# Transformer layer: three-branch attention, cross-attention to memory, and gated feed-forward

A Trainium2 kernel in Tile, and a series of changes to it. Each change is traced through the code, then its result is given.

The kernel runs three sublayers over 512 tokens of width 2048, keeping most activations transposed with features on the partitions. Most weights arrive by DMA into a ring of raw tiles, and the Scalar and Vector engines split each into a high and a low part, so that `mm3` forms a product from three matmuls accumulated in PSUM. `rstd` sums squares, takes an inverse root and spreads it over all partitions with a matmul against `ones`, which fills `rb`. `attention` handles one group of four heads and one block of 128 queries per call: it writes negated scores for the compressed, selected and windowed branches into `pr`, applies exp, scales by gate and sum, transposes block by block and accumulates into `po`. Semaphores derived from the tile accesses order the engines, and the slot counts of each tag limit how far work runs ahead.

## The inputs

The reference program's inputs, by name, type and shape:

~~~text
x: float32 [1, 512, 2048]
mem: float32 [1, 256, 2048]
rel_bias: float32 [16, 32]
ln_mix_pre: float32 [1, 2048]
ln_mix_post: float32 [1, 2048]
ln_x_pre: float32 [1, 2048]
ln_x_post: float32 [1, 2048]
ln_mem: float32 [1, 2048]
ln_ffn_pre: float32 [1, 2048]
ln_ffn_post: float32 [1, 2048]
w_in: float32 [1, 2048, 7728]
cmp_pe: float32 [1, 2, 32, 64]
cmp_w1: float32 [1, 2, 2048, 128]
cmp_w2: float32 [1, 2, 128, 64]
w_pool: float32 [1, 4, 256, 256]
pool_scale: float32 [1, 1024]
w_br_attn: float32 [1, 1024, 2048]
w_br_pool: float32 [1, 1024, 2048]
w_mix_out: float32 [1, 2048, 2048]
w_xq: float32 [1, 2048, 512]
w_xkv: float32 [1, 2048, 1024]
w_xo: float32 [1, 512, 2048]
w_gate: float32 [1, 2048, 5632]
w_up: float32 [1, 2048, 5632]
w_down: float32 [1, 5632, 2048]
~~~

## The kernel

This version passes the check below. Parts that the changes do not touch are left out, as marked.

~~~python
import math
from contextlib import ExitStack
import numpy as np
import concourse.bass as bass
import concourse.tile as tile
from concourse import mybir
F32 = mybir.dt.float32
FR = mybir.dt.float32r
I32 = mybir.dt.int32
AF = mybir.ActivationFunctionType
ALU = mybir.AluOpType
AX = mybir.AxisListType
PSUM = bass.MemoryType.PSUM
DRAM = bass.MemoryType.DRAM
P = 128
S = 512
D = 2048
KD = D // P
HEADS, GROUPS, HPG, HD = 16, 4, 4, 64
NCMP = 31
NMEM = 256
XH = 4
FF = 5632
NF = FF // P
NEG = 1e30
WINDOWS = (2, 4, 8, 16)
GAINS = ("ln_mix_pre", "ln_mix_post", "ln_x_pre", "ln_x_post", "ln_mem", "ln_ffn_pre", "ln_ffn_post")
class Net:
    def __init__(self, ctx, tc, a):
# ... lines 30 to 32 left out
        self.const = ctx.enter_context(tc.tile_pool(name="const", bufs=1))
        self.wp = ctx.enter_context(tc.tile_pool(name="wp", bufs=1))
        self.tp = ctx.enter_context(tc.tile_pool(name="tp", bufs=2))
        self.ps = ctx.enter_context(tc.tile_pool(name="ps", bufs=1, space=PSUM))
        self.dr = ctx.enter_context(tc.tile_pool(name="dr", bufs=1, space=DRAM))
        c = self.const
        right = ctx.enter_context(tc.tile_pool(name="rpad", bufs=1, side="right"))
        nc.vector.memset(right.tile([P, 8], F32, name="rpad"), 0.0)
        self.gains = c.tile([P, len(GAINS), KD], F32, name="gains")
        nc.gpsimd.dma_start(self.gains, a["gains"])
        self.ident = c.tile([P, P], F32, name="ident")
        nc.gpsimd.dma_start(self.ident, a["c_ident"])
        self.ones = c.tile([P, P], F32, name="ones")
        nc.vector.memset(self.ones, -1.0)
        self.oneD = c.tile([P, 1], F32, name="oneD")
        nc.vector.memset(self.oneD, 1.0 / D)
    def ring(self, name, dtype, n):
        if name not in self.rings:
            self.rings[name] = [[self.wp.tile([P, 1024], dtype, name=f"{name}{i}") for i in range(n)], 0]
        r = self.rings[name]
        r[1] += 1
        return r[0][(r[1] - 1) % n]
    def wtiles(self):
        return self.ring("wraw", F32, 4), self.ring("whi", FR, 3), self.ring("wlo", FR, 3)
    def psum(self, tag, shape=(P, 512)):
        bufs = dict(G=2, S=3, T=2, O=1)[tag]
        return self.ps.tile(list(shape), F32, name="ps" + tag, tag=tag, bufs=bufs)
    def last(self, *engines):
        traced = self.nc.cur_bb.bb.instructions
        return [next(i for i in reversed(traced) if i.engine == e.engine) for e in engines]
    def behind(self, last):
        ctx = ExitStack()
        for i in last:
            ctx.enter_context(self.tc.issue_after(i))
        return ctx
    def spill(self, name, n):
        return [self.dr.tile([P, S], F32, name=f"{name}{i}") for i in range(n)]
    def gain(self, name, k):
        i = GAINS.index(name)
        return self.gains[:, i, k:k + 1]
    def split(self, hi, lo, x, scale=None):
        nc = self.nc
        if scale is None:
            nc.scalar.copy(hi, x)
            nc.vector.tensor_tensor(lo, x, hi.bitcast(F32), op=ALU.subtract)
        else:
            nc.scalar.activation(hi, x, AF.Copy, scale=scale)
            nc.vector.scalar_tensor_tensor(lo, x, scale, hi.bitcast(F32), op0=ALU.mult, op1=ALU.subtract)
    def weight(self, src):
        n = src.shape[1]
        raw, hi, lo = self.wtiles()
        with self.tc.high_priority(AHEAD):
            self.nc.sync.dma_start(raw[:, :n], src)
            self.split(hi[:, :n], lo[:, :n], raw[:, :n])
        return hi, lo
    def mm3(self, ps, lh, ll, rh, rl, start, stop):
        mm = self.nc.tensor.matmul
        mm(ps, lh, rh, start=start, stop=False)
        mm(ps, lh, rl, start=False, stop=False)
        mm(ps, ll, rh, start=False, stop=stop)
    def gemm(self, ps, srcs, xs, cols=slice(0, S)):
        n = len(xs)
        k = 0
        for src in srcs:
            hi, lo = self.weight(src)
            for j in range(src.shape[1] // P):
                sl = slice(j * P, (j + 1) * P)
                xh, xl = xs[k]
                self.mm3(ps, hi[:, sl], lo[:, sl], xh[:, cols], xl[:, cols], k == 0, k == n - 1)
                k += 1
        assert k == n
    def rsqrt(self, m, nt):
        nc, sm = self.nc, self.tp
        h = sm.tile([P, nt], F32, name="rs_h", tag=f"rsh{nt}")
        nc.vector.tensor_scalar(h, m, 0.5, None, op0=ALU.mult)
        y = sm.tile([P, nt], F32, name="rs_y", tag=f"rsy{nt}")
        b = sm.tile([P, nt], F32, name="rs_b", tag=f"rsb{nt}")
        nc.vector.tensor_scalar(y.bitcast(I32), m.bitcast(I32), 1, None, op0=ALU.logical_shift_right)
        nc.vector.tensor_scalar(y.bitcast(I32), y.bitcast(I32), -1.0, float(0x5f3759df), op0=ALU.mult, op1=ALU.add)
        for _ in range(3):
            nc.vector.tensor_tensor(b, y, y, op=ALU.mult)
            nc.vector.tensor_tensor(b, b, h, op=ALU.mult)
            nc.vector.scalar_tensor_tensor(y, b, 1.5, y, op0=ALU.subtract, op1=ALU.mult)
        return y
    def inv_rms(self, ps, nt, owed):
        nc = self.nc
        m = self.tp.tile([P, nt], F32, name="rs_m", tag=f"rsm{nt}")
        if owed is None:
            nc.vector.tensor_scalar(m, ps, 1e-6, None, op0=ALU.add)
            return self.rsqrt(m, nt)
        sq = self.tp.tile([P, nt], F32, name="rs_o", tag=f"rso{nt}")
# ... lines 124 to 129 left out
    def rstd(self, stat, rb, out=None, owed=None):
        nc = self.nc
        with self.tc.high_priority(CHAIN):
            ps, nt = stat.mean(), stat.n // P
            y = self.inv_rms(ps[:, :nt], nt, owed)
            if out is not None:
                nc.vector.tensor_scalar(out, y, -1.0, None, op0=ALU.mult)
            dg = self.tp.tile([P, S], F32, name="zs", bufs=4)[:, :nt * P].rearrange("p (t q) -> p t q", q=P)
            nc.vector.tensor_tensor(dg, self.ident[:, None, :].broadcast_to([P, nt, P]),
                                    y[:, :, None].broadcast_to([P, nt, P]), op=ALU.mult)
            nc.tensor.matmul(ps[:, :nt * P], self.ones, dg.rearrange("p t q -> p (t q)"), start=True, stop=True)
            nc.scalar.copy(rb, ps[:, :nt * P])
    def rbtile(self):
        return self.const.tile([P, S], F32, name="rb", tag="rb", bufs=2)
class MeanSq:
    def __init__(self, net, pool, eng, n, name):
        self.net, self.pool, self.eng, self.n = net, pool, eng, n
        self.acc = pool.tile([P, n], F32, name=name)
        self.k = 0
    def add(self, x):
        nc = self.net.nc
        if self.k == 0:
            nc.scalar.activation(self.acc, x, AF.Square)
        else:
            sq = self.pool.tile([P, self.n], F32, name=f"sq{self.n}", bufs=3)
            nc.scalar.activation(sq, x, AF.Square)
            self.eng.tensor_tensor(self.acc, self.acc, sq, op=ALU.add)
        self.k += 1
    def mean(self):
        ps = self.net.psum("T")
        for t in range(self.n // P):
            self.net.nc.tensor.matmul(ps[:, t:t + 1], self.acc[:, t * P:(t + 1) * P], self.net.oneD,
                                      start=True, stop=True)
        return ps
def sublayer1(net):
    tc, nc, a = net.tc, net.nc, net.a
    aT = [net.dr.tile([HPG, HD, S], F32, name=f"aT{g}") for g in range(GROUPS)]
    pT = net.spill("pT", 8)
    tz = net.spill("tz", 32)
    rep = net.dr.tile([HEADS, 23, 640], F32, name="rep")
    xctx, actx, c1, c2 = ExitStack(), ExitStack(), ExitStack(), ExitStack()
    xp = xctx.enter_context(tc.tile_pool(name="xp", bufs=1, side="right"))
    at = actx.enter_context(tc.tile_pool(name="at", bufs=1))
    cp = c1.enter_context(tc.tile_pool(name="cp", bufs=1))
    xs = [(xp.tile([P, S], FR, name=f"xh{k}"), xp.tile([P, S], FR, name=f"xl{k}")) for k in range(KD)]
    vst = at.tile([P, 4, 2, GROUPS, P], FR, name="vst")
    vcs = at.tile([32, GROUPS, P], FR, name="vcs")
    gates = at.tile([P, 4, 48], F32, name="gates")
    kcT = at.tile([HD, GROUPS, 32], F32, name="kcT")
    raws = [cp.tile([P, GROUPS, 256], F32, name=f"raw{i}") for i in range(2)]
    ms = MeanSq(net, cp, nc.vector, S, "acc")
    pv = [net.psum("S") for _ in range(3)] + [net.psum("O")]
    pc = [net.psum("G") for _ in range(2)]
    for k in range(KD):
        x0 = cp.tile([P, S], F32, name="x0", bufs=3)
        with tc.high_priority(AHEAD):
            nc.sync.dma_start(x0, a["x_t"][k])
        hi, lo = net.weight(a["w_start"][k])
        xh, xl = xs[k]
        net.split(xh, xl, x0, net.gain("ln_mix_pre", k))
        ms.add(x0)
        for t in range(4):
            tk = slice(t * P, (t + 1) * P)
            net.mm3(pv[t], xh[:, tk], xl[:, tk], hi[:, 0:512], lo[:, 0:512], k == 0, k == KD - 1)
        for j in range(2):
            sl = slice(512 + j * P, 512 + (j + 1) * P)
            net.mm3(pc[j], hi[:, sl], lo[:, sl], xh, xl, k == 0, k == KD - 1)
    rb = net.rbtile()
    r = at.tile([P, 16], F32, name="rmix")[:, 0:4]
    net.rstd(ms, rb, out=r)
    def cmp_evac(ps, g):
        for i in range(2):
            src = ps[i * HD:(i + 1) * HD].rearrange("p (c e) -> p c e", e=2)
            rr = rb[i * HD:(i + 1) * HD].rearrange("p (c e) -> p c e", e=2)
            for e in range(2):
                nc.vector.tensor_tensor(raws[i][e * HD:(e + 1) * HD, g], src[:, :, e], rr[:, :, e], op=ALU.mult)
    for g in range(2):
        cmp_evac(pc[g], g)
    for t in range(4):
        src = pv[t].rearrange("p (b g d) -> p b g d", b=2, g=GROUPS)
        nc.scalar.activation(vst[:, t, :, :, 0:HD], src, AF.Copy, scale=r[:, t:t + 1])
        for b in range(2):
            nc.vector.scalar_tensor_tensor(vst[:, t, b, :, HD:P], src[:, b], r[:, t:t + 1],
                                           vst[:, t, b, :, 0:HD].bitcast(F32), op0=ALU.mult, op1=ALU.subtract)
    for g in range(2, 4):
        ps = net.psum("TG"[g - 2])
# ... lines 216 to 218 left out
    for h in range(2):
        hi, lo = net.weight(a["w_gl"][h])
        for j in range(8):
            k = h * 8 + j
            sl = slice(j * 48, j * 48 + P)
            net.mm3(ps, hi[:, sl], lo[:, sl], xs[k][0], xs[k][1], k == 0, k == KD - 1)
    gT = cp.tile([48, S], F32, name="gT")
    nc.vector.tensor_tensor(gT, ps[0:48], rb[0:48], op=ALU.mult)
    pt = net.psum("T")
    for t in range(4):
        nc.tensor.transpose(pt[:, t * 48:(t + 1) * 48], gT[:, t * P:(t + 1) * P], net.ident[0:48, 0:48])
    nc.scalar.activation(gates.rearrange("p t c -> p (t c)"), pt[:, 0:192], AF.Tanh, scale=0.5)
    nc.vector.tensor_scalar(gates, gates, 0.5, 0.5, op0=ALU.mult, op1=ALU.add)
    rmask = cp.tile([P, 48], F32, name="rmask")
    nc.gpsimd.dma_start(rmask, a["c_rmask"])
    nc.vector.tensor_tensor(gates[:, 0], gates[:, 0], rmask, op=ALU.mult)
    rel = cp.tile([HD, HEADS], F32, name="rel")
    nc.vector.memset(rel, 1.0)
    nc.gpsimd.dma_start(rel[0:32], a["rel_t"])
    oneh = cp.tile([HD, 640], F32, name="oneh")
    nc.gpsimd.dma_start(oneh, a["c_oneh"])
    vec = cp.tile([HEADS, 640], F32, name="vec")
    for c0, n in ((0, 512), (512, 128)):
        pb = net.psum("T")
        nc.tensor.matmul(pb[0:HEADS, 0:n], rel, oneh[:, c0:c0 + n], start=True, stop=True)
        nc.scalar.copy(vec[:, c0:c0 + n], pb[0:HEADS, 0:n])
    nc.gpsimd.dma_start(rep, vec[:, None, :].broadcast_to([HEADS, 23, 640]))
    hid = []
    for i in range(2):
        rh = cp.tile([P, GROUPS, 256], FR, name="rh")
        rl = cp.tile([P, GROUPS, 256], FR, name="rl")
        net.split(rh, rl, raws[i])
        pe = cp.tile([P, 16], F32, name=f"pe{i}")
        nc.gpsimd.dma_start(pe, a["cmp_pe"][i])
        ph = net.psum("O")
        pw = cp.tile([P, P], F32, name=f"pw{i}")
        for hf in range(2):
            raw, hi, lo = net.wtiles()
            nc.sync.dma_start(raw, a["cmp_w1"][i, hf])
            net.split(hi, lo, raw)
            for jj in range(4):
                j = hf * 4 + jj
                sl = slice(jj * 256, (jj + 1) * 256)
                net.mm3(ph[:, 0:256], rh[:, :, j::8], rl[:, :, j::8], hi[:, sl], lo[:, sl], j == 0, j == 7)
                for e in range(2):
                    w1 = raw[:, jj * 256 + e * P:jj * 256 + (e + 1) * P]
                    pj = pe[:, e * 8 + j:e * 8 + j + 1]
                    if j == 0 and e == 0:
                        nc.vector.tensor_scalar(pw, w1, pj, None, op0=ALU.mult)
                    else:
                        nc.vector.scalar_tensor_tensor(pw, w1, pj, pw, op0=ALU.mult, op1=ALU.add)
        pp = net.psum("T")
        nc.tensor.matmul(pp[:, 0:1], pw, net.oneD, start=True, stop=True)
        peb = cp.tile([P, 1], F32, name=f"peb{i}")
        nc.vector.tensor_scalar(peb, pp[:, 0:1], float(D), None, op0=ALU.mult)
        ab = cp.tile([P, 256], F32, name=f"ab{i}")
        nc.scalar.copy(ab, ph[:, 0:256])
        pt = net.psum("T")
        for e in range(2):
            nc.tensor.transpose(pt[:, e * P:(e + 1) * P], ab[:, e * P:(e + 1) * P], net.ident)
        hb = cp.tile([P, GROUPS, 32], F32, name=f"hb{i}")
        nc.scalar.copy(hb, pt[:, P:2 * P].rearrange("p (g c) -> p g c", c=32))
        hd = cp.tile([P, GROUPS, 32], F32, name=f"hid{i}")
        nc.vector.memset(hd, 0.0)
        nc.vector.tensor_tensor(hd[:, :, 0:NCMP], pt[:, 0:P].rearrange("p (g c) -> p g c", c=32)[:, :, 0:NCMP],
                                hb[:, :, 1:32], op=ALU.add)
        nc.scalar.activation(hd[:, :, 0:NCMP], hd[:, :, 0:NCMP], AF.Gelu_apprx_tanh, bias=peb)
        hid.append(hd)
    w2 = cp.tile([P, 2, HD], F32, name="w2")
    nc.gpsimd.dma_start(w2, a["cmp_w2"])
    pk = net.psum("T")
    nc.tensor.matmul(pk[0:HD, 0:128], w2[:, 0], hid[0].rearrange("p g n -> p (g n)"), start=True, stop=True)
    nc.scalar.copy(kcT.rearrange("p g n -> p (g n)"), pk[0:HD, 0:128])
    pk = net.psum("T")
    for g in range(GROUPS):
        nc.tensor.matmul(pk[0:32, g * HD:(g + 1) * HD], hid[1][:, g], w2[:, 1], start=True, stop=True)
    src = pk[0:32, 0:GROUPS * HD].rearrange("p (g d) -> p g d", d=HD)
    nc.scalar.copy(vcs[:, :, 0:HD], src)
    nc.vector.tensor_tensor(vcs[:, :, HD:P], src, vcs[:, :, 0:HD].bitcast(F32), op=ALU.subtract)
    c1.close()
    qp = actx.enter_context(tc.tile_pool(name="qp", bufs=1))
    def scaled(ps, factor=None):
        t = net.tp.tile([P, S], F32, name="zs", bufs=4)
        if factor is None:
            nc.vector.tensor_tensor(t, ps, rb, op=ALU.mult)
        else:
            nc.vector.scalar_tensor_tensor(t, ps, factor, rb, op0=ALU.mult, op1=ALU.mult)
        return t
    A, B = slice(0, HD), slice(HD, P)
    def q_tile(g, j):
        ps = net.psum("G")
        net.gemm(ps, a["w_qk"][g, j], xs)
        q2 = qp.tile([P, 2, S], FR, name="q2", bufs=3)
        with tc.high_priority(AHEAD):
            t = scaled(ps, -(HD ** -0.5))
            for e, (u, v) in enumerate(((A, B), (B, A))):
                nc.scalar.copy(q2[u, e], t[u])
                nc.vector.tensor_tensor(q2[v, e], t[u], q2[u, e].bitcast(F32), op=ALU.subtract)
        return q2
    def k_tile(g):
        ps = net.psum("G")
        net.gemm(ps, a["w_qk"][g, 2], xs)
        kh = qp.tile([P, 1056], FR, name="kh", bufs=2)
        kl = qp.tile([P, 1056], FR, name="kl", bufs=2)
        c = slice(0, 32)
        with tc.high_priority(AHEAD):
            t = scaled(ps)
            for u, v, cols, src in ((A, B, slice(32, 544), t[A]), (B, A, slice(544, 1056), t[B]),
                                    (A, B, c, kcT[:, g])):
                nc.scalar.copy(kh[u, cols], src)
                nc.scalar.copy(kh[v, cols], src)
                hh = kh[u, cols].bitcast(F32)
                nc.vector.tensor_tensor(kl[u, cols], src, hh, op=ALU.subtract)
                nc.vector.tensor_tensor(kl[v, cols], src, hh, op=ALU.subtract)
        return kh, kl
    def z_tile(n, tag="G"):
        ps = net.psum(tag)
        net.gemm(ps, a["w_z"][n], xs)
        with tc.high_priority(AHEAD):
            t = scaled(ps)
            nc.scalar.activation(t, t, AF.Tanh, scale=0.5)
        nc.gpsimd.dma_start(tz[n], t)
    q01 = (q_tile(0, 0), q_tile(0, 1))
    k0 = k_tile(0)
    up = c2.enter_context(tc.tile_pool(name="up", bufs=1))
    ub = [up.tile([P, 528], F32, name=f"ub{i}") for i in range(3)]
    for t in ub:
        nc.vector.memset(t[:, 0:16], 0.0)
    ic = up.tile([P, 4, 16], F32, name="ic")
    nc.gpsimd.dma_start(ic, a["c_icnt"])
    psc = up.tile([P, 16], F32, name="psc")[:, 0:8]
    nc.gpsimd.dma_start(psc, a["pool_scale"])
    def pool_mix(j):
        w = WINDOWS[j // 2]
# ... lines 353 to 361 left out
        y = net.tp.tile([P, S], F32, name="zs", bufs=4)
        nc.vector.scalar_tensor_tensor(y, cur[:, 16:], 1.0 / w, u[:, 16:], op0=ALU.mult, op1=ALU.subtract)
        e = up.tile([P, 16], F32, name="pe16")
        nc.vector.tensor_tensor(e, cur[:, 16:32], ic[:, j // 2], op=ALU.mult)
        nc.vector.tensor_tensor(y[:, 0:16], e, u[:, 16:32], op=ALU.subtract)
        yh = up.tile([P, S], FR, name="yh", bufs=3)
        yl = up.tile([P, S], FR, name="yl", bufs=3)
        net.split(yh, yl, y)
        return yh, yl
    def pool_proj(gi, ys):
        hi, lo = net.weight(a["w_pool"][gi])
        for n in range(2):
            ps = net.psum("S")
            for k in range(2):
                sl = slice((n * 2 + k) * P, (n * 2 + k + 1) * P)
                net.mm3(ps, hi[:, sl], lo[:, sl], ys[k][0], ys[k][1], k == 0, k == 1)
            o = net.tp.tile([P, S], F32, name="zs", bufs=4)
            nc.scalar.activation(o, ps, AF.Copy, scale=psc[:, 2 * gi + n:2 * gi + n + 1])
            nc.gpsimd.dma_start(pT[2 * gi + n], o)
    ys = []
    for j in range(8):
        ys.append(pool_mix(j))
        if j % 2 == 0 and j:
            pool_proj(j // 2 - 1, ys[:2])
# ... lines 386 to 389 left out
    ap = actx.enter_context(tc.tile_pool(name="ap", bufs=2))
    def load_bias(g):
        bs = []
        flat = rep.rearrange("h r c -> h (r c)")
        for hh in range(HPG):
            b = ap.tile([P, S], F32, name="bias", bufs=4)
            base = flat[4 * g + hh:4 * g + hh + 1, P - 1:P]
            src = bass.AP(tensor=base.tensor, offset=base.offset, ap=[[624, 8], [639, 16], [1, S]])
            nc.sync.dma_start(b, src)
            bs.append(b)
        return bs
    def attention(g, i, qs, kh, kl, bias):
        n = P * (i + 1)
        nn = max(256, n)
        ncv = 8 * (i + 1) - 1
        q = slice(i * P, (i + 1) * P)
        boff = (3 - i) * P
        mx = ap.tile([P, 12], F32, name="mx")
        sm = ap.tile([P, 12], F32, name="sm")
        probs = []
        pcm = net.psum("S") if i == 3 else None
        for hh in range(HPG):
            qa = qs[hh][:, q]
            pr = ap.tile([P, 1056], F32, name="pr", bufs=5)
            pw = net.psum("S")
            if i == 3:
                cm = pcm[:, hh * 32:(hh + 1) * 32]
                nc.tensor.matmul(cm, qa, kh[:, 0:32], start=True, stop=False)
                nc.tensor.matmul(cm, qa, kl[:, 0:32], start=False, stop=True)
                w0, wn = 32, S
                win = pw
            else:
                w0, wn = 0, 32 + nn
                cm = pw[:, 0:32]
                win = pw[:, 32:32 + n]
            nc.tensor.matmul(pw[:, 0:wn], qa, kh[:, w0:w0 + wn], start=True, stop=False)
            nc.tensor.matmul(pw[:, 0:wn], qa, kl[:, w0:w0 + wn], start=False, stop=True)
            pse = net.psum("S")
            nc.tensor.matmul(pse[:, 0:nn], qa, kh[:, 544:544 + nn], start=True, stop=False)
            nc.tensor.matmul(pse[:, 0:nn], qa, kl[:, 544:544 + nn], start=False, stop=True)
            b = bias[hh]
            parts = ((cm[:, 0:ncv], b[:, boff + 31:boff + n:16], pr[:, 0:ncv]),
                     (pse[:, 0:n], b[:, boff:boff + n], pr[:, 544:544 + n]),
                     (win[:, 0:n], b[:, boff:boff + n], pr[:, 32:32 + n]))
            for j, (s_, b_, o_) in enumerate(parts):
                c = hh * 3 + j
                nc.vector.tensor_tensor_reduce(out=o_, in0=s_, in1=b_, scale=1.0, scalar=3e38,
                                               op0=ALU.add, op1=ALU.min, accum_out=mx[:, c:c + 1])
            for j, (_, _, o_) in enumerate(parts):
                c = hh * 3 + j
                nc.scalar.activation(o_, o_, AF.Exp, bias=mx[:, c:c + 1], scale=-1.0, accum_out=sm[:, c:c + 1])
            probs.append(pr)
        rs = ap.tile([P, 12], F32, name="rsc")
        nc.vector.tensor_scalar(rs, sm, 1.0, None, op0=ALU.max)
        nc.vector.reciprocal(rs, rs)
        nc.vector.tensor_tensor(rs, rs, gates[:, i, 12 * g:12 * g + 12], op=ALU.mult)
        for hh in range(HPG):
            pr = probs[hh]
            for j, o_ in enumerate((pr[:, 0:ncv], pr[:, 544:544 + n], pr[:, 32:32 + n])):
                c = hh * 3 + j
                nc.vector.tensor_scalar(o_, o_, rs[:, c:c + 1], None, op0=ALU.mult)
        blocks = [(0, ncv, vcs[0:ncv, g, :])]
        for kb in range(i + 1):
            blocks.append((32 + kb * P, P, vst[:, kb, 1, g, :]))
            blocks.append((544 + kb * P, P, vst[:, kb, 0, g, :]))
        po = net.psum("O")
        for bi, (c0, w, v) in enumerate(blocks):
            pt = net.psum("T")
            for hh in range(HPG):
                nc.tensor.transpose(pt[0:w, hh * P:(hh + 1) * P], probs[hh][:, c0:c0 + w], net.ident)
            ph = ap.tile([P, S], FR, name="pth", bufs=2)
            pl = ap.tile([P, S], FR, name="ptl", bufs=2)
            net.split(ph[0:w], pl[0:w], pt[0:w])
            nc.tensor.matmul(po, v, ph[0:w], start=bi == 0, stop=False)
            nc.tensor.matmul(po, v, pl[0:w], start=False, stop=bi == len(blocks) - 1)
        t = ap.tile([HD, S], F32, name="ot", bufs=1)
        nc.scalar.copy(t, po[HD:P])
        o = ap.tile([HD, S], F32, name="oo", bufs=1)
        nc.vector.tensor_tensor(o, po[0:HD], t, op=ALU.add)
        nc.gpsimd.dma_start(aT[g][:, :, q].rearrange("h d t -> d h t"),
                            o.rearrange("d (h t) -> d h t", h=HPG))
    zs = list(range(31))
    cur = (q01, k0)
    for g in range(GROUPS):
        bias = load_bias(g)
        (qa, qb), (kh, kl) = cur
        qs = [qa[:, 0], qa[:, 1], qb[:, 0], qb[:, 1]]
        nq = []
        for i in range(4):
            attention(g, i, qs, kh, kl, bias)
            if i < 2 and g < 3:
                nq.append(q_tile(g + 1, i))
            elif i == 2 and g < 3:
                nk = k_tile(g + 1)
                z_tile(zs.pop())
            else:
                z_tile(zs.pop())
        if g < 3:
# ... lines 488 to 490 left out
    op = octx.enter_context(tc.tile_pool(name="op", bufs=1))
    def operand(src, nm):
        out = []
        for k in range(8):
            t = op.tile([P, S], F32, name="x0", bufs=3)
            nc.sync.dma_start(t, src[k])
            h = op.tile([P, S], FR, name=f"{nm}h{k}")
            l = op.tile([P, S], FR, name=f"{nm}l{k}")
            net.split(h, l, t)
            out.append((h, l))
        return out
    while len(zs) > LAST:
        z_tile(zs.pop())
    pq = operand(pT, "p")
# ... lines 505 to 508 left out
    mp = mctx.enter_context(tc.tile_pool(name="mp", bufs=1, side="right"))
    ms = [(mp.tile([P, S], FR, name=f"mh{k}"), mp.tile([P, S], FR, name=f"ml{k}")) for k in range(KD)]
    for n in range(KD):
        tb = op.tile([P, S], F32, name="tb", bufs=2)
        nc.sync.dma_start(tb, tz[16 + n])
        ta = op.tile([P, S], F32, name="ta", bufs=2)
# ... lines 515 to 517 left out
        m = net.tp.tile([P, S], F32, name="zs", bufs=4)
# ... lines 519 to 521 left out
        m2 = net.tp.tile([P, S], F32, name="zs", bufs=4)
        nc.vector.scalar_tensor_tensor(m2, ta, 1.0, ps, op0=ALU.add, op1=ALU.mult)
        nc.vector.tensor_tensor(m, m, m2, op=ALU.add)
        net.split(ms[n][0], ms[n][1], m, 0.5)
    octx.close()
    return mctx, ms
AHEAD = 1000
CHAIN = 50
LAST = 3
EARLY = 200
PAIRED = [j + i for j in range(KD // 2) for i in (0, KD // 2)]
HALVES = (slice(0, 256), slice(256, 512))
def out_tile(net, ys, stat, gain, ps, n, t, owed=False):
    y = ys[n][:, HALVES[t]]
    if owed:
        net.nc.scalar.copy(y, ps)
        stat.add(y)
    else:
        net.nc.scalar.activation(y, ps, AF.Copy, scale=gain)
        stat.add(ps)
def residual(net, pool, y, rb, res, keep, owed=None):
    nc = net.nc
    x = pool.tile([P, 256], F32, name="x0", bufs=4)
    nc.sync.dma_start(x, res)
    if owed is None:
        nc.vector.tensor_tensor(y, y, rb, op=ALU.mult)
    else:
        nc.vector.scalar_tensor_tensor(y, y, owed, rb, op0=ALU.mult, op1=ALU.mult)
    nc.vector.tensor_tensor(y, y, x, op=ALU.add)
    nc.sync.dma_start(keep, y)
def sublayer2(net, mctx, ms):
# ... lines 553 to 556 left out
    xp = xctx[0].enter_context(tc.tile_pool(name="xp2", bufs=1))
    x0 = [xp.tile([P, S], FR, name=f"x{k}") for k in range(KD)]
    xs = [[tuple(t[:, h] for h in HALVES)] for t in x0]
    yp = [yctx[i].enter_context(tc.tile_pool(name=f"yp{i}", bufs=1)) for i in range(2)]
    ys = [yp[1 - j // 4 % 2].tile([P, S], F32, name=f"y{j}") for j in range(KD)]
    nctx = ExitStack()
    km = nctx.enter_context(tc.tile_pool(name="km", bufs=1))
    rb, rbx = net.rbtile(), net.rbtile()
    rmb = km.tile([P, NMEM], F32, name="rmb")
    rm = km.tile([P, 16], F32, name="rmem")[:, 0:2]
    def mix(n, t, stat):
        ps = net.psum("G", (P, 256))
        net.gemm(ps, a["w_mix"][n], ms, HALVES[t])
        out_tile(net, ys, stat, net.gain("ln_mix_post", n), ps, n, t, t == 1)
    def mem_tile(k):
        m0 = km.tile([P, NMEM], F32, name="m0", bufs=3)
        nc.sync.dma_start(m0, a["mem_t"][k])
        return m0
    def x_input(k, t, stat):
        h = HALVES[t]
        x = ys[k][:, h]
        residual(net, km, x, rb[:, h], a["x_t"][k][:, h], x1T[k][:, h],
                 net.gain("ln_mix_post", k) if t else None)
        net.split(*xs[k][t], x, net.gain("ln_x_pre", k))
        stat.add(x)
    V = nc.vector
# ... lines 583 to 595 left out
    xp = xctx[1].enter_context(tc.tile_pool(name="xp3", bufs=1, side="right"))
    for k in range(KD):
        xs[k].append((xp.tile([P, 256], FR, name=f"xh{k}"), xp.tile([P, 256], FR, name=f"xl{k}")))
    kp = kctx.enter_context(tc.tile_pool(name="kp", bufs=1, side="right"))
    kT = [[kp.tile([P, NMEM], FR, name=f"xk{i}{h}") for i in range(2)] for h in range(XH)]
    vs = [[kp.tile([P, S], FR, name=f"xv{i}{t}") for i in range(2)] for t in range(2)]
# ... lines 602 to 604 left out
    for k in range(KD):
        mh = km.tile([P, NMEM], FR, name="mh", bufs=3)
        ml = km.tile([P, NMEM], FR, name="ml", bufs=3)
# ... lines 608 to 619 left out
    for h in range(XH):
        t = net.tp.tile([P, S], F32, name="zs", bufs=4)[:, 0:NMEM]
# ... lines 622 to 626 left out
    k2 = k2ctx.enter_context(tc.tile_pool(name="k2", bufs=1, side="right"))
    k3ctx = ExitStack()
    k3 = k3ctx.enter_context(tc.tile_pool(name="k3", bufs=1, side="right"))
    sc = P ** -0.5
    oh = [k2.tile([P, S], FR, name=f"xoh{h}") for h in range(XH)]
    ol = [k2.tile([P, S], FR, name=f"xol{h}") for h in range(XH)]
    def xq(h, split=False):
        ws = a["w_xq"][h]
        qh = k3.tile([P, S], FR, name="xqh", bufs=2)
        ql = k3.tile([P, S], FR, name="xql", bufs=2)
        z = net.tp.tile([P, S], F32, name="zs", bufs=4) if h else k3.tile([P, S], F32, name="z0")
# ... lines 638 to 658 left out
    def xattn(h, t, qh, ql):
        pts = [net.psum("T") for _ in range(2)]
        for i in range(2):
# ... lines 662 to 664 left out
            mx = k3.tile([P, 1], F32, name="xmx", bufs=2)
            nc.vector.tensor_reduce(mx, pss[:, 0:NMEM], axis=AX.X, op=ALU.max)
            nb = k3.tile([P, 1], F32, name="xnb", bufs=2)
            nc.vector.tensor_scalar(nb, mx, -sc, None, op0=ALU.mult)
            e = k3.tile([P, NMEM], F32, name="xe", bufs=2)
            sm = k3.tile([P, 1], F32, name="xsm", bufs=2)
# ... lines 671 to 676 left out
        for mb in range(2):
            ph = k3.tile([P, 256], FR, name="xph", bufs=2)
            pl = k3.tile([P, 256], FR, name="xpl", bufs=2)
# ... lines 680 to 693 left out
    ka = k2ctx.enter_context(tc.tile_pool(name="ka", bufs=1, side="right"))
    rb, rbf = net.rbtile(), net.rbtile()
    rf = net.const.tile([P, 4], F32, name="rffn")
    def wo(j, t, stat):
        hi, lo = net.weight(a["w_xo"][j])
        for jj in range(2):
            ps = net.psum("GS"[jj], (P, 256))
            for k in range(4):
                sl = slice((jj * 4 + k) * P, (jj * 4 + k + 1) * P)
                net.mm3(ps, hi[:, sl], lo[:, sl], oh[k][:, HALVES[t]], ol[k][:, HALVES[t]], k == 0, k == 3)
            n = 2 * j + jj
            out_tile(net, ys, stat, net.gain("ln_x_post", n), ps, n, t)
    def ffn_input(k, t, stat):
        h = HALVES[t]
        x = ys[k][:, h]
        residual(net, ka, x, rb[:, h], x1T[k][:, h], x2T[k][:, h])
        net.split(*xs[k][t], x, net.gain("ln_ffn_pre", k))
        stat.add(x)
# ... lines 712 to 722 left out
    def second():
        stx = MeanSq(net, ka, nc.gpsimd, 256, "sx1")
        for k in PAIRED:
            ffn_input(k, 1, stx)
        last = net.last(nc.vector, nc.scalar)
        net.rstd(stx, rbf[:, HALVES[1]], out=rf[:, 2:4])
        return last
    def close():
        k2ctx.close()
        kctx.close()
    return xctx, xs, x0, yctx, ys, rbf, rf, x2T, second, close
NPLAIN = 5
PL, NS = 4, 12
SLICES = ((0, PL), (PL + NS, PL), (2 * PL + 2 * NS, NF - 2 * PL - 2 * NS))
def ffn(net, xctx, xs, xt0, yctx, ys, rb, rf, x2T, second, close):
# ... lines 738 to 740 left out
    def swiglu(f, gate, up, cols):
        t = net.tp.tile([P, S], F32, name="zs", bufs=4)[:, cols]
        nc.vector.tensor_tensor(t, gate, rb[:, cols], op=ALU.mult)
        nc.scalar.activation(t, t, AF.Silu)
        nc.vector.tensor_tensor(t, t, up, op=ALU.mult)
        nc.gpsimd.dma_start(actT[f][:, cols], t)
# ... lines 747 to 766 left out
    with net.behind(late):
        for part, pairs in ((1, range(4)), (0, range(4, 8))):
            xt = xctx[1].enter_context(tc.tile_pool(name=f"xt{part}", bufs=1, side="right"))
            with tc.tile_pool(name=f"tf{part}", bufs=2) as tf:
                for j in pairs:
                    ts[j] = (xt.tile([P, 4, 256], FR, name=f"th{j}"), xt.tile([P, 4, 256], FR, name=f"tl{j}"))
# ... lines 773 to 778 left out
                    t = tf.tile([P, 4, 256], F32, name="tf")
# ... lines 780 to 786 left out
    fe = ectx.enter_context(tc.tile_pool(name="fe", bufs=1))
    def strassen(pool, srcs, ops):
# ... lines 789 to 807 left out
        s1 = pool.tile([P, 256], F32, name="s1")
        nc.scalar.copy(s1, p1)
        e = pool.tile([P, 7, 256], F32, name="e")
# ... lines 811 to 821 left out
    def act_tile(pool, pair, f, early=EARLY):
        x0 = pool.tile([P, S], F32, name="a1", bufs=4) if pool is fl else pool.tile([P, 2 * S], F32, name="as", bufs=2)
        x0 = x0[:, :S]
        with tc.high_priority(early):
            nc.sync.dma_start(x0, actT[f])
            net.split(*pair, x0)
        return pair
# ... lines 829 to 834 left out
    fp = fctx.enter_context(tc.tile_pool(name="fp", bufs=1))
    ys = [fp.tile([P, S], F32, name=f"y{j}") for j in range(KD)]
    fs = sctx.enter_context(tc.tile_pool(name="fs", bufs=1))
    def pairs(i, name):
        if 4 * (i + 1) <= len(spare):
            return [[t.bitcast(FR).rearrange("p (b c) -> p b c", b=2) for t in spare[4 * i + 2 * v:4 * i + 2 * v + 2]]
                    for v in range(2)]
        ts = [fs.tile([P, 4, 256], FR, name=f"{name}{v}{i}") for v in "hl"]
        return [[t[:, 0:2], t[:, 2:4]] for t in ts]
    tq = [pairs(i, "q") for i in range(NS // 2)]
    xq = [[fs.tile([P, 3, 256], FR, name=f"x{v}{i}") for v in "hl"] for i in range(NS // 2)]
    def operands(i, f):
        x = fs.tile([P, 4, 256], F32, name="as", bufs=2)
# ... lines 848 to 850 left out
        t = fs.tile([P, 4, 256], F32, name="t")
# ... lines 852 to 858 left out
    def gemm512(s, c, n, group, add):
        ws = a["w_down"][s, c]
        for g in group:
            split = [(2 * i, [v.rearrange("p (f d) -> p f d", f=2) for v in net.weight(ws[i])]) for i in g]
            add([(f + j, hi[:, j], lo[:, j]) for f, (hi, lo) in split for j in range(2)])
    def down(s, c, act):
        ps = [net.psum(("GGSS", "TTSO")[c % 2][d]) for d in range(4)]
        def add(part):
            for f, hi, lo in part:
                for d in range(4):
                    sl = slice(d * P, (d + 1) * P)
                    net.mm3(ps[d], hi[:, sl], lo[:, sl], *act[f], f == 0, f == len(act) - 1)
        gemm512(s, c, len(act), [[i] for i in range(len(act) // 2)], add)
        return ps
# ... lines 873 to 894 left out
    fl = fp = fctx.enter_context(tc.tile_pool(name="fl", bufs=1))
    for i in range(NF - f0 - PL):
        act.append(act_tile(fp, (fp.tile([P, S], FR, name=f"ah{i}"), fp.tile([P, S], FR, name=f"al{i}")), f0 + PL + i))
    y1 = [fp.tile([P, D], F32, name=f"yt{t}") for t in range(2)]
    gb = fp.tile([P, D], F32, name="gb")
    def half0(s, blocks, act):
        ps = [[net.psum("GT"[c % 2], (P, 2, 256)) for _ in range(2)] for c in blocks]
        for i in range(len(act) // 2):
            for c, pc in zip(blocks, ps):
                hi, lo = [v.rearrange("p (f d) -> p f d", f=2) for v in net.weight(a["w_down"][s, c][i])]
                for f, j in ((2 * i, 0), (2 * i + 1, 1)):
                    for d in range(4):
                        sl = slice(d * P, (d + 1) * P)
                        net.mm3(pc[d // 2][:, d % 2], hi[:, j, sl], lo[:, j, sl], *[v[:, HALVES[0]] for v in act[f]],
                                f == 0 and d % 2 == 0, f == len(act) - 1 and d % 2 == 1)
        return [v for pc in ps for v in pc]
    def half1(s, c, act):
        ps = [net.psum("SSSO"[2 * (c % 2) + t]) for t in range(2)]
        def add(part):
            for t in range(2):
                sl = slice(256 + t * P, 256 + (t + 1) * P)
                for f, hi, lo in part:
                    net.mm3(ps[t], *[v[:, sl] for v in act[f]], hi, lo, f == 0, f == len(act) - 1)
        n = len(act) // 2
        tail = 2 if c == nb - 1 else 0
        gemm512(s, c, len(act), [[i] for i in range(n - tail)] + [range(n - tail, n)], add)
        return ps
    rbo = net.rbtile()
    xr = spare + [fp.tile([P, S], F32, name=f"xr{i}") for i in range(KD - len(spare))]
# ... lines 924 to 944 left out
    sums = fp.tile([P, 2, nb], F32, name="sums")
    owed = fp.tile([P, 2, 2], F32, name="owed")
# ... lines 947 to 951 left out
    for c in range(nb):
        for t, ps in enumerate(half1(2, c, act)):
            y = y1[t][:, c * S:(c + 1) * S]
            add = nc.vector.tensor_tensor(y, y, ps, op=ALU.add)
            sq = net.tp.tile([P, S], F32, name="zs", bufs=4)
# ... lines 957 to 965 left out
            if c == nb - 1:
                with tc.high_priority(CHAIN):
                    m = fp.tile([P, 1], F32, name=f"ms{t}")
# ... lines 969 to 986 left out
def body(tc, a):
    a = dict(a)
    for n in ("w_cmp", "w_qk", "w_u", "w_z", "w_mix", "w_xq"):
        a[n] = _Halves(a[n])
    for n in ("w_brp", "w_bra"):
        a[n] = _Whole(a[n])
    a["w_down"] = _Down([a[f"w_down{i}"] for i in range(len(SLICES))])
    with ExitStack() as ctx:
        net = Net(ctx, tc, a)
        mctx, ms = sublayer1(net)
        st = sublayer2(net, mctx, ms)
        ffn(net, *st)
class _Halves:
    def __init__(self, ap):
        self.ap = ap
    def __getitem__(self, i):
        t = self.ap[i]
        return [t[0], t[1]]
class _Whole(_Halves):
    def __getitem__(self, i):
        return [self.ap[i]]
class _Down:
    def __init__(self, aps):
        self.aps = aps
    def __getitem__(self, i):
        t = self.aps[i[0]][i[1]]
        return [t[:, c:c + 1024] for c in range(0, t.shape[1], 1024)]
def _tiles(w, half=8):
    k, n = w.shape
    t = w.reshape(k // (P * half), half, P, n // P, P)
    return np.ascontiguousarray(t.transpose(3, 0, 2, 1, 4).reshape(n // P, k // (P * half), P, half * P))
# ... lines 1018 to 1078 left out
def kernel(**inputs):
# ... lines 1080 to 1084 left out
    for name, v in arrays.items():
        a[name] = nc.dram_tensor(f"in_{name}_dram", v.shape, mybir.dt.from_np(v.dtype), kind="ExternalInput").ap()
        feed[f"in_{name}_dram"] = v
    a["out"] = nc.dram_tensor("out_0_dram", (2, 256 * D), F32, kind="ExternalOutput").ap()
# ... lines 1089 to 1094 left out
~~~

## The check

Each version is built for the chip and then run in the instruction-level simulator with its race detector on. The run must end, and the outputs must be finite and agree with the reference within bounds. A version can fail by a data race (a PSUM bank conflict among them), a semaphore race, a deadlock, NaN or inf, wrong values, a read of memory that it has not written, or a refusal by the build. The simulator fills memory that was never written with NaN and refuses most reads of bytes that still belong to an earlier tile. Tile gives a tile its slot at its first write; tiles of one tag take their slots in the order in which the code first writes them, while other ready work may be reordered; a deadlock over slots is found when the kernel is built.

## Change 1, to the kernel above

~~~diff
--- before.py
+++ after.py
@@ -173,7 +173,7 @@
     cp = c1.enter_context(tc.tile_pool(name="cp", bufs=1))
     xs = [(xp.tile([P, S], FR, name=f"xh{k}"), xp.tile([P, S], FR, name=f"xl{k}")) for k in range(KD)]
     vst = at.tile([P, 4, 2, GROUPS, P], FR, name="vst")
-    vcs = at.tile([32, GROUPS, P], FR, name="vcs")
+    vcs = at.tile([P, GROUPS, P], FR, name="vcs")
     gates = at.tile([P, 4, 48], F32, name="gates")
     kcT = at.tile([HD, GROUPS, 32], F32, name="kcT")
     raws = [cp.tile([P, GROUPS, 256], F32, name=f"raw{i}") for i in range(2)]
@@ -245,9 +245,10 @@
     nc.gpsimd.dma_start(rep, vec[:, None, :].broadcast_to([HEADS, 23, 640]))
     hid = []
     for i in range(2):
-        rh = cp.tile([P, GROUPS, 256], FR, name="rh")
-        rl = cp.tile([P, GROUPS, 256], FR, name="rl")
-        net.split(rh, rl, raws[i])
+        rh = cp.tile([P, 8, P], FR, name="rh")
+        rl = cp.tile([P, 8, P], FR, name="rl")
+        net.split(*[v.rearrange("p j (g c) -> p g c j", g=GROUPS) for v in (rh, rl)],
+                  raws[i].rearrange("p g (c j) -> p g c j", j=8))
         pe = cp.tile([P, 16], F32, name=f"pe{i}")
         nc.gpsimd.dma_start(pe, a["cmp_pe"][i])
         ph = net.psum("O")
@@ -259,7 +260,7 @@
             for jj in range(4):
                 j = hf * 4 + jj
                 sl = slice(jj * 256, (jj + 1) * 256)
-                net.mm3(ph[:, 0:256], rh[:, :, j::8], rl[:, :, j::8], hi[:, sl], lo[:, sl], j == 0, j == 7)
+                net.mm3(ph[:, 0:256], rh[:, j], rl[:, j], hi[:, sl], lo[:, sl], j == 0, j == 7)
                 for e in range(2):
                     w1 = raw[:, jj * 256 + e * P:jj * 256 + (e + 1) * P]
                     pj = pe[:, e * 8 + j:e * 8 + j + 1]
@@ -293,8 +294,11 @@
     for g in range(GROUPS):
         nc.tensor.matmul(pk[0:32, g * HD:(g + 1) * HD], hid[1][:, g], w2[:, 1], start=True, stop=True)
     src = pk[0:32, 0:GROUPS * HD].rearrange("p (g d) -> p g d", d=HD)
-    nc.scalar.copy(vcs[:, :, 0:HD], src)
-    nc.vector.tensor_tensor(vcs[:, :, HD:P], src, vcs[:, :, 0:HD].bitcast(F32), op=ALU.subtract)
+    nc.scalar.copy(vcs[0:32, :, 0:HD], src)
+    nc.vector.tensor_tensor(vcs[0:32, :, HD:P], src, vcs[0:32, :, 0:HD].bitcast(F32), op=ALU.subtract)
+    none = net.ident[:, None, 0:1].broadcast_to([P, GROUPS, P])
+    for q0 in range(32, P, 32):
+        nc.vector.tensor_scalar(vcs[q0:q0 + 32], none[q0:q0 + 32], 0.0, None, op0=ALU.mult)
     c1.close()
     qp = actx.enter_context(tc.tile_pool(name="qp", bufs=1))
     def scaled(ps, factor=None):
@@ -448,20 +452,20 @@
             for j, o_ in enumerate((pr[:, 0:ncv], pr[:, 544:544 + n], pr[:, 32:32 + n])):
                 c = hh * 3 + j
                 nc.vector.tensor_scalar(o_, o_, rs[:, c:c + 1], None, op0=ALU.mult)
-        blocks = [(0, ncv, vcs[0:ncv, g, :])]
+        blocks = [(0, vcs[:, g, :])]
         for kb in range(i + 1):
-            blocks.append((32 + kb * P, P, vst[:, kb, 1, g, :]))
-            blocks.append((544 + kb * P, P, vst[:, kb, 0, g, :]))
+            blocks.append((32 + kb * P, vst[:, kb, 1, g, :]))
+            blocks.append((544 + kb * P, vst[:, kb, 0, g, :]))
         po = net.psum("O")
-        for bi, (c0, w, v) in enumerate(blocks):
+        for bi, (c0, v) in enumerate(blocks):
             pt = net.psum("T")
             for hh in range(HPG):
-                nc.tensor.transpose(pt[0:w, hh * P:(hh + 1) * P], probs[hh][:, c0:c0 + w], net.ident)
+                nc.tensor.transpose(pt[:, hh * P:(hh + 1) * P], probs[hh][:, c0:c0 + P], net.ident)
             ph = ap.tile([P, S], FR, name="pth", bufs=2)
             pl = ap.tile([P, S], FR, name="ptl", bufs=2)
-            net.split(ph[0:w], pl[0:w], pt[0:w])
-            nc.tensor.matmul(po, v, ph[0:w], start=bi == 0, stop=False)
-            nc.tensor.matmul(po, v, pl[0:w], start=False, stop=bi == len(blocks) - 1)
+            net.split(ph, pl, pt)
+            nc.tensor.matmul(po, v, ph, start=bi == 0, stop=False)
+            nc.tensor.matmul(po, v, pl, start=False, stop=bi == len(blocks) - 1)
         t = ap.tile([HD, S], F32, name="ot", bufs=1)
         nc.scalar.copy(t, po[HD:P])
         o = ap.tile([HD, S], F32, name="oo", bufs=1)
~~~

The change widens `vcs` to 128 partitions with zeroed rows 32 to 127, stores `rh` and `rl` grouped by `j`, and makes every attention block transpose and multiply a full 128 columns. Two things are to be checked: whether the split through the rearranged views puts in `rh[:, j]` the values that `rh[:, :, j::8]` held, and whether every column of `pr[:, 0:128]` is written before its transpose.

`split` writes `rh` through the view "p j (g c) -> p g c j" with four groups, so column `c*8 + j` of group `g` in `raws[i]` lands at `rh[:, j, g*32 + c]`. `rh[:, j]` is therefore 128 columns in `(g c)` order, the same elements that `rh[:, :, j::8]` took, and `rl` uses the same view. The first place holds.

A head's `pr` is first written by three `tensor_tensor_reduce` calls, into `pr[:, 0:ncv]`, `pr[:, 32:32 + n]` and `pr[:, 544:544 + n]`, and the Exp and `tensor_scalar` steps rewrite the same ranges. In the first call of `attention`, `i` is 0, `ncv` is 7 and `n` is 128. The first block has `c0` equal to 0 and transposes `probs[hh][:, c0:c0 + P]`, which includes columns 7 to 31. No line writes those 25 columns.

They become partitions 7 to 31 of `pt`, where the simulator's NaN fill for unwritten memory appears. The zeroed rows of `vcs` start only at 32. On a chip, leftover bytes would meet the real value rows 7 to 30, so the harm is not confined to the simulator.

Verdict: it produces NaN or inf.

Result: the version produced NaN or inf.

~~~text
NonfiniteError: psT_2023 has 6400 nan elements, 9.765625%
~~~

## Change 2, to the kernel above

~~~diff
--- before.py
+++ after.py
@@ -173,7 +173,7 @@
     cp = c1.enter_context(tc.tile_pool(name="cp", bufs=1))
     xs = [(xp.tile([P, S], FR, name=f"xh{k}"), xp.tile([P, S], FR, name=f"xl{k}")) for k in range(KD)]
     vst = at.tile([P, 4, 2, GROUPS, P], FR, name="vst")
-    vcs = at.tile([32, GROUPS, P], FR, name="vcs")
+    vcs = at.tile([P, GROUPS, P], FR, name="vcs")
     gates = at.tile([P, 4, 48], F32, name="gates")
     kcT = at.tile([HD, GROUPS, 32], F32, name="kcT")
     raws = [cp.tile([P, GROUPS, 256], F32, name=f"raw{i}") for i in range(2)]
@@ -245,9 +245,10 @@
     nc.gpsimd.dma_start(rep, vec[:, None, :].broadcast_to([HEADS, 23, 640]))
     hid = []
     for i in range(2):
-        rh = cp.tile([P, GROUPS, 256], FR, name="rh")
-        rl = cp.tile([P, GROUPS, 256], FR, name="rl")
-        net.split(rh, rl, raws[i])
+        rh = cp.tile([P, 8, P], FR, name="rh")
+        rl = cp.tile([P, 8, P], FR, name="rl")
+        net.split(*[v.rearrange("p j (g c) -> p g c j", g=GROUPS) for v in (rh, rl)],
+                  raws[i].rearrange("p g (c j) -> p g c j", j=8))
         pe = cp.tile([P, 16], F32, name=f"pe{i}")
         nc.gpsimd.dma_start(pe, a["cmp_pe"][i])
         ph = net.psum("O")
@@ -259,7 +260,7 @@
             for jj in range(4):
                 j = hf * 4 + jj
                 sl = slice(jj * 256, (jj + 1) * 256)
-                net.mm3(ph[:, 0:256], rh[:, :, j::8], rl[:, :, j::8], hi[:, sl], lo[:, sl], j == 0, j == 7)
+                net.mm3(ph[:, 0:256], rh[:, j], rl[:, j], hi[:, sl], lo[:, sl], j == 0, j == 7)
                 for e in range(2):
                     w1 = raw[:, jj * 256 + e * P:jj * 256 + (e + 1) * P]
                     pj = pe[:, e * 8 + j:e * 8 + j + 1]
@@ -293,8 +294,11 @@
     for g in range(GROUPS):
         nc.tensor.matmul(pk[0:32, g * HD:(g + 1) * HD], hid[1][:, g], w2[:, 1], start=True, stop=True)
     src = pk[0:32, 0:GROUPS * HD].rearrange("p (g d) -> p g d", d=HD)
-    nc.scalar.copy(vcs[:, :, 0:HD], src)
-    nc.vector.tensor_tensor(vcs[:, :, HD:P], src, vcs[:, :, 0:HD].bitcast(F32), op=ALU.subtract)
+    nc.scalar.copy(vcs[0:32, :, 0:HD], src)
+    nc.vector.tensor_tensor(vcs[0:32, :, HD:P], src, vcs[0:32, :, 0:HD].bitcast(F32), op=ALU.subtract)
+    none = net.ident[:, None, 0:1].broadcast_to([P, GROUPS, P])
+    for q0 in range(32, P, 32):
+        nc.vector.tensor_scalar(vcs[q0:q0 + 32], none[q0:q0 + 32], 0.0, None, op0=ALU.mult)
     c1.close()
     qp = actx.enter_context(tc.tile_pool(name="qp", bufs=1))
     def scaled(ps, factor=None):
@@ -411,6 +415,7 @@
         for hh in range(HPG):
             qa = qs[hh][:, q]
             pr = ap.tile([P, 1056], F32, name="pr", bufs=5)
+            nc.gpsimd.memset(pr[:, ncv:32], 0.0)
             pw = net.psum("S")
             if i == 3:
                 cm = pcm[:, hh * 32:(hh + 1) * 32]
@@ -448,20 +453,20 @@
             for j, o_ in enumerate((pr[:, 0:ncv], pr[:, 544:544 + n], pr[:, 32:32 + n])):
                 c = hh * 3 + j
                 nc.vector.tensor_scalar(o_, o_, rs[:, c:c + 1], None, op0=ALU.mult)
-        blocks = [(0, ncv, vcs[0:ncv, g, :])]
+        blocks = [(0, vcs[:, g, :])]
         for kb in range(i + 1):
-            blocks.append((32 + kb * P, P, vst[:, kb, 1, g, :]))
-            blocks.append((544 + kb * P, P, vst[:, kb, 0, g, :]))
+            blocks.append((32 + kb * P, vst[:, kb, 1, g, :]))
+            blocks.append((544 + kb * P, vst[:, kb, 0, g, :]))
         po = net.psum("O")
-        for bi, (c0, w, v) in enumerate(blocks):
+        for bi, (c0, v) in enumerate(blocks):
             pt = net.psum("T")
             for hh in range(HPG):
-                nc.tensor.transpose(pt[0:w, hh * P:(hh + 1) * P], probs[hh][:, c0:c0 + w], net.ident)
+                nc.tensor.transpose(pt[:, hh * P:(hh + 1) * P], probs[hh][:, c0:c0 + P], net.ident)
             ph = ap.tile([P, S], FR, name="pth", bufs=2)
             pl = ap.tile([P, S], FR, name="ptl", bufs=2)
-            net.split(ph[0:w], pl[0:w], pt[0:w])
-            nc.tensor.matmul(po, v, ph[0:w], start=bi == 0, stop=False)
-            nc.tensor.matmul(po, v, pl[0:w], start=False, stop=bi == len(blocks) - 1)
+            net.split(ph, pl, pt)
+            nc.tensor.matmul(po, v, ph, start=bi == 0, stop=False)
+            nc.tensor.matmul(po, v, pl, start=False, stop=bi == len(blocks) - 1)
         t = ap.tile([HD, S], F32, name="ot", bufs=1)
         nc.scalar.copy(t, po[HD:P])
         o = ap.tile([HD, S], F32, name="oo", bufs=1)
~~~

The change widens `vcs` to 128 zero-padded partitions, groups `rh` and `rl` by `j`, makes every attention block 128 wide, and clears `pr[:, ncv:32]` with a GpSimd memset. Two things are to be checked: whether the memset and the three score writes leave every column of `pr[:, 0:128]` finite before its transpose, and whether the padded rows of `vcs` add exactly zero to `po`.

The memset writes `pr[:, ncv:32]`, and the three `tensor_tensor_reduce` calls write `0:ncv`, `32:32 + n` and `544:544 + n`. With `n` at least 128, columns 0 to 159 are all covered; for `i` equal to 0 the memset supplies 7 to 31. The Exp activation takes the row minimum `mx` as bias with `scale=-1.0`, so its exponent is never above 0, and `rs` divides by a sum held at 1 or more. Every column of `pr[:, 0:128]` is finite, and the later scaling leaves the memset columns at 0.0.

Rows 32 to 127 of `vcs` are written in three steps of 32 as a column of `net.ident` times 0.0, across all 128 columns of each group, so both the high and low halves are zero. In the first block, partitions `ncv` to 31 of `ph` and `pl` are zeros against real rows, and partitions 32 to 127 are finite window probabilities against zero rows.

Each padded product is exactly zero, so `po` receives only the `ncv` compressed terms from that block.

Verdict: it passes the check.

Result: the version passed the check.

## Change 3, on top of change 2

~~~diff
--- before.py
+++ after.py
@@ -453,20 +453,20 @@
             for j, o_ in enumerate((pr[:, 0:ncv], pr[:, 544:544 + n], pr[:, 32:32 + n])):
                 c = hh * 3 + j
                 nc.vector.tensor_scalar(o_, o_, rs[:, c:c + 1], None, op0=ALU.mult)
-        blocks = [(0, vcs[:, g, :])]
+        blocks = [(0, ncv, vcs[0:ncv, g, :])]
         for kb in range(i + 1):
-            blocks.append((32 + kb * P, vst[:, kb, 1, g, :]))
-            blocks.append((544 + kb * P, vst[:, kb, 0, g, :]))
+            blocks.append((32 + kb * P, P, vst[:, kb, 1, g, :]))
+            blocks.append((544 + kb * P, P, vst[:, kb, 0, g, :]))
         po = net.psum("O")
-        for bi, (c0, v) in enumerate(blocks):
+        for bi, (c0, w, v) in enumerate(blocks):
             pt = net.psum("T")
             for hh in range(HPG):
-                nc.tensor.transpose(pt[:, hh * P:(hh + 1) * P], probs[hh][:, c0:c0 + P], net.ident)
+                nc.tensor.transpose(pt[0:w, hh * P:(hh + 1) * P], probs[hh][:, c0:c0 + w], net.ident)
             ph = ap.tile([P, S], FR, name="pth", bufs=2)
             pl = ap.tile([P, S], FR, name="ptl", bufs=2)
-            net.split(ph, pl, pt)
-            nc.tensor.matmul(po, v, ph, start=bi == 0, stop=False)
-            nc.tensor.matmul(po, v, pl, start=False, stop=bi == len(blocks) - 1)
+            net.split(ph[0:w], pl[0:w], pt[0:w])
+            nc.tensor.matmul(po, v, ph[0:w], start=bi == 0, stop=False)
+            nc.tensor.matmul(po, v, pl[0:w], start=False, stop=bi == len(blocks) - 1)
         t = ap.tile([HD, S], F32, name="ot", bufs=1)
         nc.scalar.copy(t, po[HD:P])
         o = ap.tile([HD, S], F32, name="oo", bufs=1)
~~~

The change gives each attention block its width `w` again, so the compressed block transposes and multiplies only `ncv` columns, while the memset and the padded `vcs` stay. Two things are to be checked: whether `pt`, `ph` and `pl` are read only in the partitions `0:w` written for that block, and whether `vcs[0:ncv, g, :]` pairs each probability column with its own value row.

For each block the four transposes write `pt[0:w, hh * P:(hh + 1) * P]`, which together fill all 512 columns of partitions `0:w`. `net.split(ph[0:w], pl[0:w], pt[0:w])` reads exactly those partitions and writes the same ones. The two matmuls read `ph[0:w]` and `pl[0:w]` in turn and contract over `w` rows: 7, 15, 23 or 31 for the compressed block and 128 for the others. Nothing above `w` in a reused slot is read.

Column `c` of the compressed scores comes from `kh[:, 0:32]`, which `k_tile` fills from `kcT[:, g]`, so `c` is the index of a compressed key. Row `c` of `vcs` comes from `hid[1][:, g]` as the stationary operand into `pk[0:32, ...]`, with the same index. Taking columns `0:ncv` and `vcs[0:ncv, g, :]` keeps each probability with its value row, and `ncv` never exceeds 31, inside the 32 rows written from `pk`.

The memset columns `ncv:32` and the `vcs` rows from 32 up have no reader left. The products dropped from this block were all zero, so `po` keeps its value.

Verdict: it passes the check.

Result: the version passed the check.

## Change 4, to the kernel above

~~~diff
--- before.py
+++ after.py
@@ -43,7 +43,7 @@
         self.ident = c.tile([P, P], F32, name="ident")
         nc.gpsimd.dma_start(self.ident, a["c_ident"])
         self.ones = c.tile([P, P], F32, name="ones")
-        nc.vector.memset(self.ones, -1.0)
+        nc.vector.memset(self.ones, -0.375)
         self.oneD = c.tile([P, 1], F32, name="oneD")
         nc.vector.memset(self.oneD, 1.0 / D)
     def ring(self, name, dtype, n):
@@ -52,6 +52,8 @@
         r = self.rings[name]
         r[1] += 1
         return r[0][(r[1] - 1) % n]
+    def kept(self, order):
+        return [*order[-3:], *order[:-3]]
     def wtiles(self):
         return self.ring("wraw", F32, 4), self.ring("whi", FR, 3), self.ring("wlo", FR, 3)
     def psum(self, tag, shape=(P, 512)):
@@ -78,9 +80,9 @@
         else:
             nc.scalar.activation(hi, x, AF.Copy, scale=scale)
             nc.vector.scalar_tensor_tensor(lo, x, scale, hi.bitcast(F32), op0=ALU.mult, op1=ALU.subtract)
-    def weight(self, src):
+    def weight(self, src, into=None):
         n = src.shape[1]
-        raw, hi, lo = self.wtiles()
+        raw, hi, lo = self.wtiles() if into is None else (self.ring("wraw", F32, 4), *into)
         with self.tc.high_priority(AHEAD):
             self.nc.sync.dma_start(raw[:, :n], src)
             self.split(hi[:, :n], lo[:, :n], raw[:, :n])
~~~

The change fills `ones` with -0.375 instead of -1.0, adds a method `kept`, and gives `weight` an optional `into` that replaces the `whi` and `wlo` ring tiles. Two things are to be checked: whether the matmul of `ones` with `dg` in `rstd` still gives `rb` the scale its readers need, and whether calls of `weight` without `into` take the same ring tiles as before.

In `rstd`, `dg` holds `y` on a diagonal: for each `t`, element (q, q) is `y[q, t]`. The Trainium skill, page "TensorE: Matmul & The Clock Gate", gives a matmul as `lhsT.T @ rhs`, so every partition of `ps` receives the fill value of `ones` times `y[q, t]`. The other output is `out`, computed as `y` times -1.0. With `ones` at -1.0, `rb` and `out` carry the same number per token. With -0.375, `rb` holds 0.375 of it while `out` is unchanged.

In `sublayer1`, `vst` is scaled by `r`, which is `out`, and is right. `scaled` multiplies both queries and keys by `rb`, so selected and windowed scores shrink by 0.375 squared, 0.140625. Exp does not cancel a factor on its argument. The gate input `gT` and `raws` also shrink, ahead of Tanh and Gelu.

At the second place, `weight` without `into` still calls `self.wtiles()` and advances each ring by one, and `kept` has no printed caller. That part is harmless, but the finite outputs are far from the reference.

Verdict: it gives wrong values.

Result: the version gave wrong values.

~~~text
output 0 (1, 512, 2048): relative error 6.573e-01 (under 2e-2 is asked for); farthest at (0, 415, 1218): -0.2590622901916504 for 6.371116638183594
~~~

## Change 5, on top of change 3

~~~diff
--- before.py
+++ after.py
@@ -415,7 +415,6 @@
         for hh in range(HPG):
             qa = qs[hh][:, q]
             pr = ap.tile([P, 1056], F32, name="pr", bufs=5)
-            nc.gpsimd.memset(pr[:, ncv:32], 0.0)
             pw = net.psum("S")
             if i == 3:
                 cm = pcm[:, hh * 32:(hh + 1) * 32]
~~~

The change removes the GpSimd memset that cleared `pr[:, ncv:32]` at the start of each head in `attention`. Two things are to be checked: whether every later read of `pr` stays within columns that the three `tensor_tensor_reduce` writes cover, and whether the five `pr` slots can still be taken and released in order now that one of those writes is the first.

The readers of `pr` after the scores are the Exp activations, the `tensor_scalar` by `rs[:, c:c + 1]` and the transposes. The first two use the slices `0:ncv`, `32:32 + n` and `544:544 + n`. The transposes take `probs[hh][:, c0:c0 + w]`: `0:ncv` for the compressed block, then 128 columns at `32 + kb * P` and at `544 + kb * P` for `kb` up to `i`, ending at `32 + n` and `544 + n`. These are exactly the ranges of the three `tensor_tensor_reduce` writes. Columns `ncv:32`, which the memset cleared, have no reader.

Each call of `attention` makes four `pr` tiles, and the tag has five slots. A head's first write is now the reduce into `pr[:, 0:ncv]`, issued in head order. All reads of a call's four tiles stand in the code before the next call's first reduce, and they need nothing from that next call.

The code order therefore never holds more than four live tiles, and an older slot can always be released. No unwritten column is read and no wait closes on itself.

Verdict: it passes the check.

Result: the version passed the check.

## Change 6, on top of change 2

~~~diff
--- before.py
+++ after.py
@@ -260,7 +260,7 @@
             for jj in range(4):
                 j = hf * 4 + jj
                 sl = slice(jj * 256, (jj + 1) * 256)
-                net.mm3(ph[:, 0:256], rh[:, j], rl[:, j], hi[:, sl], lo[:, sl], j == 0, j == 7)
+                net.mm3(ph[:, 0:256], rh[:, :, j::8], rl[:, :, j::8], hi[:, sl], lo[:, sl], j == 0, j == 7)
                 for e in range(2):
                     w1 = raw[:, jj * 256 + e * P:jj * 256 + (e + 1) * P]
                     pj = pe[:, e * 8 + j:e * 8 + j + 1]
~~~

The change makes the stationary operands of the compression matmul `rh[:, :, j::8]` and `rl[:, :, j::8]`, while both tiles keep the shape `[P, 8, P]` and the split's rearranged views. Two things are to be checked: whether these slices select the elements of `raws[i]` that belong to the weight slice for `j`, and whether the rows of `ph` come in the `(g c)` order that `hb` and `hd` assume.

The split stores column `c*8 + j` of group `g` at `rh[:, j, g*32 + c]`, so the middle axis of the `[P, 8, P]` tile is `j` and the last is `(g c)`. The slice `rh[:, :, j::8]` now takes all eight middle indices and every eighth column: 8 times 16, still 128 stationary columns, so the shapes agree and every byte read has been written.

At `j` equal to 1 the weight slice needs the columns `c*8 + 1` of `raws[i]`. The slice's first element is `rh[:, 0, 1]`, which is column 8 of group 0, a residue of 0. Only the 16 columns with middle index `j` carry the right residue; the other 112 pair data with another offset's weights.

Row 16 of `ph` should be group 0, `c` equal to 16. At `j` equal to 0 it comes from `rh[:, 1, 0]`, column 1 of group 0. `hb` and `hd` still read the transposed rows as `(g c)` with 32 per group. `hid` is therefore wrong for both keys and values, and through `kcT` and `vcs` the compressed branch adds finite but wrong terms.

Verdict: it gives wrong values.

Result: the version gave wrong values.

~~~text
output 0 (1, 512, 2048): relative error 1.657e-01 (under 2e-2 is asked for); farthest at (0, 33, 661): -1.3290401697158813 for 1.9628174304962158
~~~
